# A change to a kernel

A Trainium2 kernel in raw Bass. Each change is traced through the code before it is run; then its result is given, and at the end why.

## The inputs

From the reference program:

~~~python
D_MODEL = 1024
BATCH = 1
SEQ = 2048
DEPTH = 1
CHUNK = 64
N_META = 16
HEAD_DIM = 64
N_Q_HEADS = 16
N_KV_HEADS = 2
Q_PER_KV = N_Q_HEADS // N_KV_HEADS
ATTN_WIDTH = N_Q_HEADS * HEAD_DIM
KV_WIDTH = N_KV_HEADS * HEAD_DIM
WINDOW = 128
WINDOW_CHUNKS = WINDOW // CHUNK
ROT_DIM = HEAD_DIM // 4
ROPE_THETA = 500000.0
POOL_WINDOWS = (2, 4, 8, 16)
N_POOL_GROUPS = len(POOL_WINDOWS)
POOL_WIDTH = D_MODEL
POOL_GROUP_DIM = POOL_WIDTH // N_POOL_GROUPS
MIX_WIDTH = ATTN_WIDTH + POOL_WIDTH
SPLIT_SIZES = (ATTN_WIDTH, KV_WIDTH, KV_WIDTH, ATTN_WIDTH, POOL_WIDTH, POOL_WIDTH)
IN_WIDTH = sum(SPLIT_SIZES)
SPLIT_POINTS = tuple(int(s) for s in np.cumsum(SPLIT_SIZES)[:-1])
EPS = 1e-6
NEG_INF = -1e30
kernel_name = "hymba_swa_sink_pool_hybrid"
_drawn_inputs = setup_inputs
def setup_inputs(seed: int = 0) -> dict:
    key = jax.random.key(seed)
    ks = jax.random.split(key, 9)
    f32 = jnp.float32
    x = jax.random.normal(ks[0], (BATCH, SEQ, D_MODEL), f32)
    meta_tokens = jax.random.normal(ks[1], (N_META, D_MODEL), f32)
    norm_gain = 1.0 + 0.02 * jax.random.normal(ks[2], (DEPTH, D_MODEL), f32)
    w_in = jax.random.normal(ks[3], (DEPTH, D_MODEL, IN_WIDTH), f32) * (D_MODEL ** -0.5)
    attn_sinks = jax.random.normal(ks[4], (DEPTH, N_Q_HEADS), f32)
    w_pool = jax.random.normal(ks[5], (DEPTH, N_POOL_GROUPS, POOL_GROUP_DIM, POOL_GROUP_DIM), f32) * (POOL_GROUP_DIM ** -0.5)
    pool_scale = 1.0 + 0.1 * jax.random.normal(ks[6], (DEPTH, POOL_WIDTH), f32)
    w_out = jax.random.normal(ks[7], (DEPTH, MIX_WIDTH, D_MODEL), f32) * (MIX_WIDTH ** -0.5)
    final_norm_gain = 1.0 + 0.02 * jax.random.normal(ks[8], (D_MODEL,), f32)
    return {"x": x, "meta_tokens": meta_tokens, "norm_gain": norm_gain, "w_in": w_in,
            "attn_sinks": attn_sinks, "w_pool": w_pool, "pool_scale": pool_scale,
            "w_out": w_out, "final_norm_gain": final_norm_gain}
def setup_inputs(seed=0):
    import zlib
    import numpy as np
    out = dict(_drawn_inputs(seed))
    spreads = {}
    factors = {'meta_tokens': 2.77, 'norm_gain': 5.472, 'attn_sinks': 8.0, 'final_norm_gain': 2.996}
    for name, (base, spread) in spreads.items():
        noise = np.random.default_rng([zlib.crc32(name.encode()), seed]).standard_normal(out[name].shape)
        drawn = base * np.exp(spread * noise) if base else spread * noise
        out[name] = jnp.asarray(drawn.astype(out[name].dtype))
    for name, factor in factors.items():
        out[name] = (out[name] * factor).astype(out[name].dtype)
    return out
~~~

## The kernel

This version passes the check below. Parts that the changes do not touch are left out, as marked.

~~~python
from contextlib import ExitStack
import numpy as np
import concourse.bass as bass
from concourse import mybir
F32 = mybir.dt.float32
F32R = mybir.dt.float32r
ACT = mybir.ActivationFunctionType
ALU = mybir.AluOpType
AXX = mybir.AxisListType.X
P = 128
D = 1024
KT = D // P
SEQ = 2048
META = 16
CH = 64
HD = 64
HALVES = 2
TOK = SEQ // HALVES
NTT = TOK // P
NCH = TOK // CH
TB = 512
NTB = TOK // TB
HT = 8
PT = 8
NG = 4
KEYS = META + 2 * CH
KPITCH = KEYS + META
# ... lines 28 to 31 left out
SCALE = HD ** -0.5
# ... lines 33 to 36 left out
PRODUCTS = 7
# ... lines 38 to 41 left out
TPG = NTT // TG
C_ADDS = PRODUCTS * TPG
# ... lines 44 to 55 left out
def build(nc, x, meta, wa, wu, wb, wp, wq, gain_n, gain_f, consts, ident_d, rot, rot_meta, out):
# ... lines 57 to 62 left out
    with ctx:
# ... lines 64 to 73 left out
        zh, zh_at = place("zh", [P, NTT, KT, P], F32R)
        zl, zl_at = place("zl", [P, NTT, KT, P], F32R)
        rows_in = [at(offset + 4 * TPG * D, name, [P, TPG, NTB, TB]) for name, offset in (("rows0", zh_at), ("rows1", zl_at))]
# ... lines 77 to 87 left out
        rows = [[rows_in[0][:, t, :, :] for t in range(TPG)], [gates[:, NTB * t:NTB * (t + 1), 0:TB] for t in range(TPG)]]
        gainf1 = gates[:, HT - NTB:HT, TB:2 * TB]
# ... lines 90 to 100 left out
        junk = at(pool_at + 12288, "junk", [P, D])
# ... lines 102 to 119 left out
        vtok, vtok_at = place("vtok", [P, NTT, P])
# ... lines 121 to 131 left out
        stat, _ = place("stat", [P, 72])
# ... lines 133 to 137 left out
        mprod, _ = place("mprod", [P, 2 * P])
        assert cursor[0] <= 229344, cursor[0]
        sinks, pscale = cst[:, 10:18], cst[:, 18:26]
        wh, wl = wsplit[:, :, 0, :], wsplit[:, :, 1, :]
        mx, negm, sarg, esink = (stat[:, 8 * i:8 * i + 8] for i in range(4))
        den, dsum, rden, pgate = (stat[:, 8 * i:8 * i + 8] for i in range(4, 8))
        f_ss, f_sd, f_rs = (stat[:, 8 * i:8 * i + 4] for i in range(3))
# ... lines 145 to 150 stand in the diff
        PTB, PTM = (SPARE, OB), PB[0]
        def sem(name):
            return ctx.enter_context(nc.semaphore(name))
        x_last, x_part = sem("x_last"), sem("x_part")
        ident_in = sem("ident_in")
        const_in = sem("const_in")
        meta_in = sem("meta_in")
        gn_first, gn_in = sem("gn_first"), sem("gn_in")
        gf_in = sem("gf_in")
# ... lines 160 to 164 left out
        out_last = sem("out_last")
# ... lines 166 to 180 left out
        o_done, o_gate = sem("o_done"), sem("o_gate")
        ks_in = sem("ks_in")
        vw_in = sem("vw_in")
        u_in, u_sum, u_pool, u_halo = (sem("u_" + n) for n in ("in", "sum", "pool", "halo"))
        gs_hi, gs_lo, gs_first = sem("gs_hi"), sem("gs_lo"), sem("gs_first")
        c_done, h_add, r_copy = sem("c_done"), sem("h_add"), sem("r_copy")
        t_in, t_step, wt_out = sem("t_in"), sem("t_step"), sem("wt_out")
# ... lines 188 to 193 stand in the diff
        cu_in = [sem(f"cu_in{i}") for i in range(4)]
        cp_in = [sem(f"cp_in{i}") for i in range(2)]
        cu_hi, cu_lo, cp_hi, cp_lo = sem("cu_hi"), sem("cu_lo"), sem("cp_hi"), sem("cp_lo")
        cm_done, cm_sb = sem("cm_done"), sem("cm_sb")
        wc_out = [sem(f"wc_out{i}") for i in range(2)]
        p_gate = sem("p_gate")
# ... lines 200 to 213 left out
        def quarter(z, tokens, rows):
            return z[:, 4 * tokens:4 * tokens + 4, 4 * rows:4 * rows + 4, :]
# ... lines 216 to 239 left out
        def queries(j, half):
            return qk[:, half * NCH // 2:(half + 1) * NCH // 2, 1 + j, :]
# ... lines 242 to 249 left out
        ANEW = [True, True, False, True, False, False, False]
        def c_bank(p, t):
            return ps[:, BANK[p] + t, :]
        def step_done(eng, h, s):
# ... lines 254 to 256 left out
            else:
                eng.wait_ge(c_done, C_ADDS * h + TPG * (p + 1))
# ... lines 259 to 288 left out
        def _(sp):
            def load(b, slot, src, size=1024, slot_first=False):
                if not slot_first:
                    sp.wait_ge(w_lo, b - 1)
                sp.dma_start(wraw[:, slot, 0:size], src).then_inc(w_in[slot], 16)
            def load_pool(g):
                if g >= 2:
                    sp.wait_ge(cp_lo, g - 1)
                sp.dma_start(cpraw[:, g % 2, :], wp[g]).then_inc(cp_in[g % 2], 16)
                for ct in range(2):
                    i = 2 * g + ct
                    if i >= 4:
                        sp.wait_ge(cu_lo, i - 3)
                    sp.dma_start(curaw[:, i % 4, :], wu[g, ct]).then_inc(cu_in[i % 4], 16)
            load_pool(0)
            load_pool(1)
            for t in range(2):
                sp.dma_start(xr[:, t, :], x[0, t]).then_inc(x_first[t], 16)
            sp.dma_start(gainn[:, :], gain_n).then_inc(gn_first, 16)
            load_pool(2)
            load_pool(3)
            for t in range(2, 4):
                sp.dma_start(xr[:, t, :], x[0, t]).then_inc(x_first[t], 16)
            load(0, 0, wa[0], slot_first=True)
            load(1, 1, wa[1], slot_first=True)
            for h in range(HALVES):
# ... lines 315 to 317 left out
                def gates_out(j):
                    sp.wait_ge(pb_free[0], FREES * h + j + 1 + CREDIT)
                    sp.wait_ge(pb_free[1], FREES * h + j + 1 + CREDIT)
                    sp.dma_start(gd[j], gstage[:, :]).then_inc(g_out, 16)
# ... lines 322 to 325 left out
                def gates_back(c):
                    cols = slice(4 * CH * c, 4 * CH * (c + 1))
                    sp.dma_start(gates[:, 0:HT - 1, cols], gd[:, :, cols].rearrange("j p t -> p j t")).then_inc(g_back, 16)
                for i in range(1, 1 + PAIR0):
# ... lines 330 to 333 left out
                    if i == 1:
                        sp.wait_ge(z_hi, NTT * (h + 1))
                        sp.wait_ge(z_lo, NTT * (h + 1))
                        for part, z in enumerate((zh, zl)):
                            sp.dma_start(za[part].rearrange("p t (k c) -> p t k c", c=P), quarter(z, 1, 0).bitcast(F32)).then_inc(za_out, 16)
                for b in range(NBLK):
                    sp.wait_ge(w_lo, block_s(h, b) - 1)
                    for half, (jj, prod) in enumerate(STREAM[2 * b:2 * b + 2]):
                        if prod > 3:
                            sums_out(sp, jj)
                        sp.dma_start(wraw[:, b % 2, half * TB:half * TB + TB], weight_of(PAIR0 + jj, prod)).then_inc(ws_in[b % 2], 16)
                    gates_behind(b)
                if h == 0:
                    composed(sp)
# ... lines 348 to 350 left out
                sp.wait_ge(g_out, 16 * (HT - 1) * (h + 1))
                sp.wait_ge(x_done, NPROD * h + place_of(HT - 1, 6) + 1)
                gates_back(0)
                sp.wait_ge(x_done, NPROD * h + place_of(HT - 1, 5) + 1)
                for part, z in enumerate((zh, zl)):
                    sp.dma_start(quarter(z, 1, 0).bitcast(F32), za[part].rearrange("p t (k c) -> p t k c", c=P)).then_inc(za_back, 16)
# ... lines 357 to 361 left out
                with sp.Fori(1, NG) as g:
                    for r in range(2):
                        load(block_b(h, g, r), r, wc[g, r])
                    for r in range(2):
                        load(block_b(h, g, 2 + r), r, wb[g, r])
                for p, (_, w_src) in enumerate(FACTORS):
                    if h == 0 and p == 2:
                        sp.wait_ge(wt_out, 16 * 2 * KT)
# ... lines 370 to 383 stand in the diff
            gp = nc.gpsimd
            gp.memset(warm[:, :].bitcast(F32), 0.0).then_inc(zero_r, 1)
            gp.dma_start(ident[:, :], ident_d).then_inc(ident_in, 16)
            gp.dma_start(cst[:, :], consts).then_inc(const_in, 16)
            gp.dma_start(rotm[:, :, :], rot_meta).then_inc(const_in, 16)
            gp.dma_start(meta_rows[:, :], meta).then_inc(meta_in, 16)
            gp.memset(kw[:, :], 0.0).then_inc(s_done, CREDIT)
            gp.memset(vw[:, 0, :], 0.0).then_inc(o_gate, CREDIT)
            gp.memset(vw[:, 1, :], 0.0).then_inc(o_done, CREDIT)
            def load_tables(h):
                gp.dma_start(cos_t[:, :], rot[h, 0]).then_inc(rot_tab, 16)
                gp.dma_start(sin_t[:, :], rot[h, 1]).then_inc(rot_tab, 16)
            def store_row(h, tg, t):
                pool.wait_ge(f_out, NTT * h + TPG * tg + t + 1)
                gp.dma_start(out[h, TPG * (1 - tg) + t].rearrange("p (b n) -> p b n", n=TB), rows[tg][t]).then_inc(out_done[tg], 16)
            def store_product(g):
                pool.wait_ge(cm_sb, 2 * g + 2)
                for dt in range(2):
                    gp.dma_start(wc[g, dt], cout[:, g % 2, dt, :]).then_inc(wc_out[g % 2], 16)
            def load_rows(h, t):
                pool.wait_ge(z_t, NTT * h + t - 4 + 1)
                gp.dma_start(xr[:, t - 4, :], x[h, t]).then_inc(x_in[t - 4], 16)
            FIRST, EARLY = 4, 2
            def weights_in(i):
# ... lines 408 to 410 left out
                for tile in range(2):
                    gp.dma_start(qk[:, NCH // 2 * tile:NCH // 2 * (tile + 1), slot, :],
                                 chunks(wa[2 + 2 * (PAIR0 + i // 2) + tile])[:, i % 2:NCH:2, :]).then_inc(ta_in[slot], 16)
            def weights_sum(i):
# ... lines 415 to 417 left out
                for k, (o, a, b) in enumerate(((b11, b12, b11), (b12, b22, b12), (b22, b22, b11), (b21, b21, b22))):
                    gp.tensor_tensor(o, a, b, ALU.subtract).then_inc(ta_step, 1)
                    pool.wait_ge(ta_step, 4 * i + k + 1)
                gp.dma_start(chunks(wat[i // 2].rearrange("p q n -> p (q n)"))[:, i % 2:2 * NCH:2, :], qk[:, :, slot, :]).then_inc(ta_out[slot], 16)
# ... lines 422 to 424 left out
            for h in range(HALVES):
# ... lines 426 to 432 left out
                else:
                    for t in range(4, NTT):
# ... lines 435 to 445 left out
                def times_cos(r):
                    settle(pool)
                    pool.wait_ge(rot_sw, r + 1)
                    gp.tensor_tensor(rotsrc[:, :], rotsrc[:, :], cos_t[:, :], ALU.mult).then_inc(rot_cos, 1)
                times_cos((1 + HT) * h)
                if h == 0:
                    pool.wait_ge(km_sw, 1)
                    gp.tensor_tensor(km[:, :], km[:, :], rotm[:, 0, :], ALU.mult).then_inc(km_chain, 1)
                    gp.tensor_tensor(kms[:, :], kms[:, :], rotm[:, 1, :], ALU.mult).then_inc(km_chain, 1)
                    pool.wait_ge(km_chain, 2)
                    gp.tensor_tensor(km[:, :], km[:, :], kms[:, :], ALU.add).then_inc(km_chain, 1)
# ... lines 457 to 459 left out
                    for end in (slice(0, META), slice(KPITCH - META, KPITCH)):
                        gp.tensor_copy(kw[:, end], km[:, :]).then_inc(km_done, 1)
                    pool.wait_ge(m_ev, 2)
                    for kv in range(2):
                        last = gp.tensor_tensor(vmm[:, META * kv:META * kv + META], vm[:, :], cst[:, kv:kv + 1].to_broadcast([P, META]), ALU.mult)
                    last.then_inc(vmm_r, 1)
# ... lines 466 to 468 left out
                def window_keys(pair, slot):
                    settle(pool)
                    pool.wait_ge(s_done, NCH * h + 2 * pair + slot + CREDIT)
                    gp.tensor_copy(kw[:, META + CH * slot:META + CH * slot + CH], qk[:, 2 * pair + slot, 0, :]).then_inc(ks_in, 1)
# ... lines 473 to 477 left out
                def quarters_in(i):
                    if i > 0:
                        pool.wait_ge(wt_out, 16 * i)
                    cols = slice(i % 4 * TB // 2, (i % 4 + 1) * TB // 2)
                    gp.dma_start(tq[:, :, :], wq[:, i // 4, :, cols].rearrange("q p n -> p q n")).then_inc(t_in, 16)
                def quarters_sum(i):
                    b11, b12, b21, b22 = (tq[:, q, :] for q in range(4))
                    pool.wait_ge(t_in, 16 * (i + 1))
                    for k, (o, a, b) in enumerate(((b11, b12, b11), (b12, b22, b12), (b22, b22, b11), (b21, b21, b22))):
                        gp.tensor_tensor(o, a, b, ALU.subtract).then_inc(t_step, 1)
                        pool.wait_ge(t_step, 4 * i + k + 1)
                    cols = slice(i % 4 * TB // 2, (i % 4 + 1) * TB // 2)
                    gp.dma_start(wt[:, i // 4, :, cols].rearrange("q p n -> p q n"), tq[:, :, :]).then_inc(wt_out, 16)
                pool.wait_ge(rot_done, (1 + HT) * (h + 1))
                gp.memset(ubuf[:, 0:PRE - META], 0.0).then_inc(u_halo, 1)
# ... lines 493 to 508 left out
                gp.tensor_tensor(gsl_first[:, :], gates[:, 0, 0:TB], gsh[:, 0, :].bitcast(F32), ALU.subtract).then_inc(gs_first, 1)
# ... lines 510 to 512 left out
                gp.dma_start(gainf[:, :], gain_f).then_inc(gf_in, 16)
                if h + 1 < HALVES:
                    gp.dma_start(gainn[:, :], gain_n).then_inc(gn_in, 16)
                    pool.wait_ge(p_gate, PT * (h + 1))
                    load_tables(h + 1)
                for tg in (1, 0):
                    for t in range(TPG):
                        gp.dma_start(rows_in[tg][:, t, :, :], x[h, TPG * (1 - tg) + t].rearrange("p (b n) -> p b n", n=TB)).then_inc(res_in[tg], 16)
                if h + 1 < HALVES:
                    pool.wait_ge(c_used, C_MID * h + 1)
                    pool.wait_ge(wt_out, 16 * 2 * KT)
                    for t in range(TPG):
# ... lines 525 to 530 stand in the diff
                pool.wait_ge(out_done[tg], 16 * TPG * (HALVES - tg))
        @block.scalar
        def _(act):
            sc = nc.scalar
            def split_hi(h, pos, slot, size=1024, after_a=False):
                if isinstance(pos, tuple):
                    b = block_c(h, *pos)
# ... lines 538 to 542 left out
                sc.activation(wh[:, slot, 0:size], wraw[:, slot, 0:size], ACT.Copy).then_inc(w_hi, 1)
            def square(src, junk, acc):
                return sc.activation(junk, src, ACT.Square, scale=1.0 / 32.0, accum_out=acc)
            def z_head(h, t):
# ... lines 547 to 550 left out
                square(xr[:, t % 4, :], junk[:, :], ssq[:, t % 4:t % 4 + 1]).then_inc(z_ssq, 1)
                act.wait_ge(z_ssq, NTT * h + t + 1)
                sc.activation(std[:, t % 4:t % 4 + 1], ssq[:, t % 4:t % 4 + 1], ACT.Sqrt, bias=epst).then_inc(z_std, 1)
            def z_tail(h, t):
                act.wait_ge(z_t, NTT * h + t + 1)
                sc.activation(zh[:, t, :, :].rearrange("p k t -> p (k t)"),
                              ps[:, z_bank(h, t):z_bank(h, t) + 2, :].rearrange("p b n -> p (b n)"), ACT.Copy).then_inc(z_hi, 1)
            def final_stats(h, t, spill=junk[:, :].rearrange("p (b n) -> p b n", n=TB)):
                k = NTT * h + t
                tg, i = divmod(t, TPG)
                act.wait_ge(h_add, C_ADDS * h + TPG * (5 + tg) + i + 1)
                src, bias = rows[tg][i], epst
                if tg > 0:
                    act.wait_ge(f_bias, h + 1)
                    src, spill, bias = src[:, 1, :], spill[:, 1, :], f_b1[:, i:i + 1]
                square(src, spill, f_ss[:, t % 4:t % 4 + 1]).then_inc(f_ssq, 1)
                act.wait_ge(f_ssq, k + 1)
                sc.activation(f_sd[:, t % 4:t % 4 + 1], f_ss[:, t % 4:t % 4 + 1], ACT.Sqrt, bias=bias).then_inc(f_std, 1)
            def copy_meta(count):
                act.wait_ge(m_prod, count + 1)
                sc.activation(mprod[0:2 * META, :], ps[0:2 * META, SPARE, 0:2 * P], ACT.Copy).then_inc(m_sb, 1)
            def turned_hi(g):
                for ct in range(2):
# ... lines 574 to 577 left out
                    sc.activation(cuh[:, i % 4, :], curaw[:, i % 4, :], ACT.Copy).then_inc(cu_hi, 1)
            def copy_product(g, parts=range(2)):
                if g >= 2:
                    act.wait_ge(wc_out[g % 2], 16 * 2 * (g // 2))
                for part in parts:
                    act.wait_ge(cm_done, 2 * g + part + 1)
                    sc.activation(cout[:, g % 2, :, part * TB:part * TB + TB].rearrange("p d (k c) -> p k d c", c=P),
                                  ps[:, 2 * part:2 * part + 2, :].rearrange("p b (j d c) -> p (b j) d c", d=2, c=P),
                                  ACT.Copy).then_inc(cm_sb, 1)
            for h in range(HALVES):
                if h == 0:
                    act.wait_ge(eps_r, 1)
                    sc.activation(f_sd[:, 3:4], epst, ACT.Sqrt)
# ... lines 591 to 613 left out
                def to_rotary(h, a, r):
                    for tb in range(NTB):
# ... lines 616 to 618 left out
                        i = sc.activation(rotsrc[:, tb * TB:tb * TB + TB], ps[:, PB[tb], :], ACT.Copy)
# ... lines 620 to 694 left out
                for q, (jj, prod) in enumerate(STREAM):
                    j = PAIR0 + jj
                    if prod in (7, 1, 6):
# ... lines 698 to 700 left out
                        there = z_keep(j) if prod == 7 else queries(j, 0 if prod == 1 else 1)
# ... lines 702 to 704 left out
                    if prod in (5, 3):
# ... lines 706 to 715 left out
                        src = gate_tile_at(h, j)[:, tb * TB:tb * TB + TB] if prod == 5 or j + 1 == HT else s_bank(j, prod)
                        sc.activation(wsum[:, tb * TB:tb * TB + TB], src, ACT.Tanh, scale=0.5).then_inc(tanh_r, 1)
# ... lines 718 to 722 left out
                def exponents(n):
                    act.wait_ge(s_negm, n + 1)
                    for kv in range(2):
                        for u in range(4):
                            i = sc.activation(probs[:, u, kv * KEYS:kv * KEYS + KEYS], score_tile(u, kv), ACT.Exp,
                                              bias=negm[:, 4 * kv + u:4 * kv + u + 1], scale=SCALE,
                                              accum_out=den[:, 4 * kv + u:4 * kv + u + 1])
                            if kv == 0 and u == 1:
                                act.wait_ge(s_sarg, n + 1)
                                sc.activation(esink, sarg, ACT.Exp)
# ... lines 733 to 736 left out
                def attend_group(g, last):
                    for sub in range(4):
                        n = NCH * h + 4 * g + sub
                        def copy_out(tb):
                            if sub < 2:
# ... lines 742 to 744 left out
                                sc.activation(ubuf[:, PRE + tb * TB:PRE + tb * TB + TB], ps[:, PB[tb], :], ACT.Copy).then_inc(u_in, 1)
# ... lines 746 to 755 left out
                        sc.activation(vw[lo_p:hi_p, :, :], vtok[lo_p:hi_p, 2 * g + sub // 2, :].rearrange("p (k d) -> p k d", k=2),
                                      ACT.Copy).then_inc(vw_in, 1)
                        if last and sub == 3:
                            act.wait_ge(o_gate, NCH * h + NCH // TG + CREDIT)
                            for k in range(2):
                                sc.activation(gsh[:, k, :], gate_half[0][:, k, :], ACT.Copy).then_inc(gs_hi, 1)
                        act.wait_ge(t_done, n + 1)
                        for kv in range(2):
                            sc.activation(pt[:, kv, :], ps[:, PTB[kv], :], ACT.Copy).then_inc(pt_hi, 1)
                        for u in range(4):
                            i = sc.activation(ptm[0:32, u * P:u * P + P], ps[32 * u:32 * u + 32, PTM, 0:P], ACT.Copy)
                        i.then_inc(pt_hi, 1)
                        act.wait_ge(pt_hi, 4 * n + 3)
                        sc.activation(ptm[64:96, :], ptm[0:32, :].bitcast(F32), ACT.Copy).then_inc(pt_hi, 1)
                        copy_out(1)
                        if not (last and sub == 3):
# ... lines 772 to 776 left out
                def gated_hi(s):
# ... lines 778 to 782 left out
                    sc.activation(gsh[:, s % 4, :], FACTORS[p][0][:, k, :], ACT.Copy).then_inc(gs_hi, 1)
# ... lines 784 to 788 left out
                for s in range(C_STEPS):
# ... lines 790 to 792 left out
                    elif s % 2 == 0 and h + 1 < HALVES:
# ... lines 794 to 797 left out
                    if p == 4 and k % 2 == 1:
                        t = k // 2
                        act.wait_ge(h_add, C_ADDS * h + TPG + t + 1)
                        act.wait_ge(sum4, KT * h + NTB * t + 1)
                        act.wait_ge(gs_lo, (C_STEPS - 1) * h + 2 * KT + NTB * t)
                        sc.activation(rows[1][t][:, 0, :], rows_in[1][:, t, 0, :], ACT.Copy).then_inc(r_copy, 1)
                        square(rows_in[1][:, t, 0, :], junk[:, 0:TB], f_s1[:, t:t + 1]).then_inc(f_early, 1)
                        act.wait_ge(f_early, TPG * h + t + 1)
                    if p == 5 and k < 4 and h + 1 < HALVES:
# ... lines 807 to 814 stand in the diff
            def split_lo(b, slot, size=1024):
                dve.wait_ge(w_hi, b + 1)
                ve.tensor_tensor(wl[:, slot, 0:size], wraw[:, slot, 0:size], wh[:, slot, 0:size].bitcast(F32), ALU.subtract).then_inc(w_lo, 1)
            def hold():
                ve.memset(small[:, 13:14], 0.0)
            for tb in range(NTB):
                ve.memset(small[:, 14 + tb:15 + tb], 0.0).then_inc(pb_free[tb], CREDIT)
            ve.memset(epst, EPS).then_inc(eps_r, 1)
            def z_head(h, t):
                i = t % 4
                dve.wait_ge(z_std, NTT * h + t + 1)
                ve.reciprocal(rstd[:, i:i + 1], std[:, i:i + 1]).then_inc(z_rstd, 1)
                dve.wait_ge(z_rstd, NTT * h + t + 1)
                ve.scalar_tensor_tensor(xr[:, i, :], xr[:, i, :], rstd[:, i:i + 1], gainn[:, :], ALU.mult, ALU.mult).then_inc(z_norm, 1)
            def z_tail(h, t):
                dve.wait_ge(z_hi, NTT * h + t + 1)
# ... lines 831 to 833 left out
            def final_rows(h, t, parts=(slice(0, NTB),)):
                k = NTT * h + t
                i = t % 4
                dve.wait_ge(f_std, k + 1)
                ve.reciprocal(f_rs[:, i:i + 1], f_sd[:, i:i + 1]).then_inc(f_rstd, 1)
                dve.wait_ge(f_rstd, k + 1)
                row = rows[t // TPG][t % TPG]
                gain = (gainf[:, :].rearrange("p (b n) -> p b n", n=TB), gainf1)[t // TPG]
                if t == TPG:
                    dve.wait_ge(gf_in, 32 * (h + 1))
                for part in parts:
                    ve.scalar_tensor_tensor(row[:, part, :], row[:, part, :], f_rs[:, i:i + 1], gain[:, part, :], ALU.mult, ALU.mult).then_inc(f_out, 1)
# ... lines 846 to 875 left out
            for h in range(HALVES):
# ... lines 877 to 880 left out
                def swap(r):
# ... lines 882 to 885 left out
                    ve.tensor_tensor(swapped[:, :], swapped[:, :], sin_t[:, :], ALU.mult).then_inc(rot_sin, 1)
                def times_cos(r):
                    dve.wait_ge(rot_sw, r + 1)
                    ve.tensor_tensor(rotsrc[:, :], rotsrc[:, :], cos_t[:, :], ALU.mult).then_inc(rot_cos, 1)
                def rotate(r, dst):
# ... lines 891 to 893 left out
                    ve.tensor_tensor(dst, rotsrc[:, :].rearrange("p (c t) -> p c t", t=CH),
                                     swapped[:, :].rearrange("p (c t) -> p c t", t=CH), ALU.add).then_inc(rot_done, 1)
                def meta_sum(dst, count):
                    dve.wait_ge(m_done, count + 1)
                    ve.tensor_reduce(dst, ps[:, SPARE, 2 * P:2 * P + 2 * META].rearrange("p (l t) -> p t l", l=2), AXX, ALU.add).then_inc(m_ev, 1)
                def silu(dst, use, count, tb):
                    dve.wait_ge(tanh_r, count)
                    ve.scalar_tensor_tensor(dst, wsum[:, tb * TB:tb * TB + TB], 1.0, ps[:, PB[tb], :], ALU.add, ALU.mult).then_inc(pb_free[tb], 1)
# ... lines 902 to 988 left out
                for q, (jj, prod) in enumerate(STREAM):
                    j = PAIR0 + jj
                    r = (1 + HT) * h + 1 + j
                    if prod in (2, 4):
                        half = prod // 4
# ... lines 994 to 1040 left out
                def attend_group(g, last):
                    for sub in range(4):
# ... lines 1043 to 1061 left out
                        for half in range(2):
                            heads = slice(4 * half, 4 * half + 4)
                            dve.wait_ge(s_exp, 2 * n + half + 1)
                            ve.tensor_tensor(dsum[:, heads], den[:, heads], esink[:, heads], ALU.add).then_inc(d_sum, 1)
                            dve.wait_ge(d_sum, 2 * n + half + 1)
                            ve.reciprocal(rden[:, heads], dsum[:, heads]).then_inc(d_rcp, 1)
                            dve.wait_ge(d_rcp, 2 * n + half + 1)
                            pr, at_meta = probs[:, :, half * KPITCH:half * KPITCH + 2 * CH], META0 + META * half
                            ve.tensor_tensor(pmeta[:, :, half, :], probs[:, :, at_meta:at_meta + META],
                                             rden[:, heads].unsqueeze(2).to_broadcast([P, 4, META]), ALU.mult)
                            ve.tensor_tensor(pr, pr, rden[:, heads].unsqueeze(2).to_broadcast([P, 4, 2 * CH]), ALU.mult).then_inc(p_ready, 1)
# ... lines 1073 to 1085 left out
                        if not (last and sub == 3):
                            maxima(n + 1)
                        gate_tile(1)
                        if last and sub == 3:
# ... lines 1090 to 1096 left out
                        ve.scalar_tensor_tensor(gslice, ps[:, OB, :].rearrange("p (j t) -> p j t", t=CH), 0.5, gslice, ALU.mult, ALU.mult).then_inc(o_gate, 1)
                        if sub >= 2:
# ... lines 1099 to 1101 left out
                            ve.scalar_tensor_tensor(gates[:, HT + i, :], pooled[:, sub - 2, :], stat[:, bass.ds(56 + i, 1)],
                                                    gates[:, HT + i, :], ALU.mult, ALU.mult).then_inc(p_gate, 1)
# ... lines 1104 to 1111 left out
                def add_rows(p, t):
                    dve.wait_ge(c_done, C_ADDS * h + TPG * p + t + 1)
                    for tg, dh in GOES[p]:
                        there = rows_in[tg][:, t, dh, :]
                        ve.tensor_tensor(rows[1][t][:, 1, :] if p == 6 else there, c_bank(p, t), there, ALU.add).then_inc(h_add, 1)
                gated_lo(2)
                for s in range(C_STEPS):
                    b = s // 2 + 1
                    if s % 2 == 0 and (b < C_BLOCKS or h + 1 < HALVES):
# ... lines 1121 to 1124 left out
                    if p == 0:
# ... lines 1126 to 1129 left out
                        ve.tensor_tensor(asum[:, k, :], gate_half[2][:, k, :], gate_half[3][:, k, :], ALU.add).then_inc(sum1, 1)
# ... lines 1131 to 1146 left out
                    if p == 5 and k < 4 and h + 1 < HALVES:
                        if k == 0:
                            dve.wait_ge(gn_in, 16 * (h + 1))
                        z_head(h + 1, k)
                    if p == 6 and k == 2:
                        dve.wait_ge(f_early, TPG * (h + 1))
                        dve.wait_ge(r_copy, TPG * (h + 1))
                        ve.tensor_tensor(f_b1, f_s1, epst.to_broadcast([P, TPG]), ALU.add).then_inc(f_bias, 1)
                    if p == 6 and 2 <= k < 2 + TPG:
# ... lines 1156 to 1166 stand in the diff
            def rhs_z(z, tb, k):
                return z[:, tb * (TB // P):(tb + 1) * (TB // P), k, :]
            def project_k0():
                pe.wait_ge(w_hi, block_a(h, 0) + 1)
                for pair in range(2):
                    cols = slice(2 * P * pair, 2 * P * (pair + 1))
                    pe.wait_ge(z_hi, NTT * h + 2 * pair + 2)
                    for k in range(KT):
                        te.matmul(ps[:, 0, cols], wh[:, 0, k * P:k * P + P], zh[:, 2 * pair:2 * pair + 2, k, :], start=pair == 0 and k == 0, stop=False)
                pe.wait_ge(w_lo, block_a(h, 0) + 1)
                for k in range(KT):
                    te.matmul(ps[:, 0, :], wl[:, 0, k * P:k * P + P], rhs_z(zh, 0, k), start=False, stop=False)
                pe.wait_ge(z_lo, NTT * h + 4)
                for k in range(KT):
                    last = te.matmul(ps[:, 0, :], wh[:, 0, k * P:k * P + P], rhs_z(zl, 0, k), start=False, stop=k == KT - 1)
                last.then_inc(pb_done[0], 1)
            def project(slot, tb, k0, k1, bank=None):
                bank = tb if bank is None else bank
                for k in range(k0, k1):
                    w_h, w_l = wh[:, slot, k * P:k * P + P], wl[:, slot, k * P:k * P + P]
                    te.matmul(ps[:, PB[bank], :], w_h, rhs_z(zh, tb, k), start=k == 0, stop=False)
                    te.matmul(ps[:, PB[bank], :], w_h, rhs_z(zl, tb, k), start=False, stop=False)
                    last = te.matmul(ps[:, PB[bank], :], w_l, rhs_z(zh, tb, k), start=False, stop=k == KT - 1)
                if k1 == KT:
                    last.then_inc(pb_done[bank], 1)
                return last
            def project_meta(slot):
                for k in range(KT):
                    last = te.matmul(ps[0:2 * META, SPARE, 0:2 * P], zm[:, k, :, :].rearrange("p l t -> p (l t)"),
                                     wsplit[:, slot, :, k * P:k * P + P], start=k == 0, stop=k == KT - 1)
                last.then_inc(m_prod, 1)
            def turn_meta(count):
                pe.wait_ge(m_sb, count + 1)
                for l in range(2):
                    last = te.matmul(ps[:, SPARE, 2 * P:2 * P + 2 * META], mprod[0:2 * META, l * P:l * P + P],
                                     ident[0:2 * META, 0:2 * META], start=l == 0, stop=l == 1)
                last.then_inc(m_done, 1)
            def z_transpose(h, t):
                pe.wait_ge(z_norm, NTT * h + t + 1)
# ... lines 1206 to 1209 left out
                elif t > 3:
                    pe.wait_ge(z_lo, NTT * h + t - 2)
                    if h == 0:
                        pe.wait_ge(cm_sb, 2 * NG)
                    elif t < 6:
                        pe.wait_ge(z_lo, NTT * h + t - 1)
                elif t == 3:
                    pe.wait_ge(z_lo, NTT * h + 1)
                elif h > 0:
                    pe.wait_ge(h_add, C_ADDS * h - (TPG if t < 2 else 0))
                for k in range(KT):
                    last = te.transpose(ps[:, z_bank(h, t) + k // 4, (k % 4) * P:(k % 4) * P + P], xr[:, t % 4, k * P:k * P + P], ident[:, :])
                last.then_inc(z_t, 1)
            pe.wait_ge(zero_r, 1)
            with pe.Fori(0, WARM // 4):
                for _ in range(4):
                    te.matmul(ps[:, SPARE, 0:KPITCH], warm[:, 0:P], warm[:, :], start=True, stop=True)
            pe.wait_ge(ident_in, 16)
            def product(g):
                pe.wait_ge(cp_lo, g + 1)
                for part in range(2):
                    if g > 0:
                        pe.wait_ge(cm_sb, 2 * (g - 1) + part + 1)
                    for ct in range(2):
                        i = 2 * g + ct
                        if part == 0:
                            pe.wait_ge(cu_lo, i + 1)
                        m_h, m_l = (w[:, g % 2, ct * 2 * P:(ct + 1) * 2 * P] for w in (cph, cpl))
                        for k in range(4 * part, 4 * part + 4):
                            u_h, u_l = (w[:, i % 4, k * P:k * P + P] for w in (cuh, cul))
                            po = ps[:, k // 2, k % 2 * 2 * P:(k % 2 + 1) * 2 * P]
                            te.matmul(po, u_h, m_h, start=ct == 0 and k % 2 == 0, stop=False)
                            te.matmul(po, u_h, m_l, start=False, stop=False)
                            last = te.matmul(po, u_l, m_h, start=False, stop=ct == 1 and k % 2 == 1)
                    last.then_inc(cm_done, 1)
            for h in range(HALVES):
# ... lines 1246 to 1274 left out
                if h == 0:
                    pe.wait_ge(zm_step, 4)
                    for k in range(KT):
                        last = te.transpose(ps[:, SPARE, k * META:k * META + META], meta_rows[:, k * P:k * P + P], ident[0:META, 0:META])
# ... lines 1279 to 1298 left out
                for m in range(NTT):
                    last = te.transpose(ps[:, m // 4, (m % 4) * P:(m % 4) * P + P], wsum[:, m * P:m * P + P], ident[:, :])
# ... lines 1301 to 1319 left out
                for q, (jj, prod) in enumerate(STREAM):
# ... lines 1321 to 1338 left out
                    for k in range(4):
                        at_w = (q % 2 * 4 + k) * P
                        w_h, w_l = wh[:, q // 2 % 2, at_w:at_w + P], wl[:, q // 2 % 2, at_w:at_w + P]
                        te.matmul(bank, w_h, z_h[:, :, k, :], start=anew and k == 0, stop=False, skip_group_check=True)
                        te.matmul(bank, w_h, z_l[:, :, k, :], start=False, stop=False, skip_group_check=True)
                        last = te.matmul(bank, w_l, z_h[:, :, k, :], start=False, stop=k == 3, skip_group_check=True)
                    last.then_inc(x_done, 1)
# ... lines 1346 to 1348 left out
                def scores(n, c):
                    pe.wait_ge(ks_in, n + 1)
                    for u in range(4):
                        for kv in range(2):
                            rows_kv = slice(kv * HD, kv * HD + HD)
                            window = slice(META * (1 - kv), META * (1 - kv) + KEYS)
                            last = te.matmul(score_tile(u, kv), qk[rows_kv, c, 1 + 2 * u:3 + 2 * u, :].rearrange("p j t -> p (j t)"),
                                             kw[rows_kv, window], start=True, stop=True)
                    last.then_inc(s_done, 1)
                for tb in range(NTB):
                    pe.wait_ge(pb_free[tb], FREES * h + HT - 1 + CREDIT)
                def attend_group(g, last_group):
                    for sub in range(4):
# ... lines 1362 to 1391 left out
                        def transposes(kv):
                            for u in range(4):
                                last = te.transpose(ps[:, PTB[kv], u * P:u * P + P], probs[:, u, kv * KPITCH:kv * KPITCH + 2 * CH], ident[:, :])
                            return last
# ... lines 1396 to 1402 left out
                        te.transpose(ps[:, PTM, 0:P], pmeta[:, :, :, :].rearrange("p u k t -> p (u k t)"), ident[:, :])
# ... lines 1404 to 1411 left out
                        pe.wait_ge(vw_in, n + 1)
                        ob = ps[:, OB, :]
                        for kv in range(2):
                            te.matmul(ps[kv * HD:kv * HD + HD, OB, :], vw[:, kv, :], pt[:, kv, :], start=True, stop=False)
                        if very_last:
                            project(slot, 1, KT - 1, KT)
                        pe.wait_ge(pt_lo, n + 1)
# ... lines 1419 to 1427 stand in the diff
                    else:
                        pe.wait_ge(gs_lo, (C_STEPS - 1) * h + s)
                    for t in ts:
                        if k == 0 and p == 1 and t == 0:
                            pe.wait_ge(o_gate, NCH * (h + 1) + CREDIT)
                        elif k == 0 and p == 1 and t == PB[0] - BANK[1]:
                            for tb in range(NTB):
                                pe.wait_ge(pb_free[tb], FREES * (h + 1) + CREDIT)
                        elif k == 0 and p > 1:
                            pe.wait_ge(h_add, C_ADDS * h + TPG * (p - 2) + t + 1)
# ... lines 1438 to 1446 stand in the diff
                        last.then_inc(c_used, 1)
# ... lines 1448 to 1457 stand in the diff
    inv = (np.float32(500000.0) ** (-np.arange(half, dtype=np.float32) * np.float32(2.0 / (HD // 4)))).astype(np.float32)
    ang = np.arange(META + SEQ, dtype=np.float32)[None, :] * inv[:, None]
    cos, sin = np.cos(ang).astype(np.float32), np.sin(ang).astype(np.float32)
    c = np.ones((HD, META + SEQ), np.float32)
    s = np.zeros((HD, META + SEQ), np.float32)
    c[0:half], c[half:2 * half] = cos, cos
    s[0:half], s[half:2 * half] = -sin, sin
    return np.concatenate([c, c]), np.concatenate([s, s])
def kernel(x, meta_tokens, norm_gain, w_in, attn_sinks, w_pool, pool_scale, w_out, final_norm_gain):
# ... lines 1467 to 1473 left out
    def tiles(cols):
        t = w[:, np.stack(cols)]
        return np.ascontiguousarray(t.reshape(KT, P, len(cols), P).transpose(2, 1, 0, 3).reshape(len(cols), P, KT * P))
    cols = [np.arange(k0, k0 + P), np.arange(v0, v0 + P)]
    for j in range(HT):
        cols += [q0 + pairs[j], g0 + pairs[j]]
    wa = tiles(cols)
    cols = []
    for g in range(NG):
        cols += [np.arange(p0 + (2 * g + i) * P, p0 + (2 * g + i + 1) * P) for i in range(2)]
    wb = tiles(cols).reshape(NG, 2, P, KT * P)
    wu = np.ascontiguousarray(w[:, u0:p0].T.reshape(NG, 2, P, D))
    wp = np.ascontiguousarray(np.asarray(w_pool)[0].reshape(NG, 2, P, 2 * P).transpose(0, 2, 1, 3).reshape(NG, P, 4 * P))
    rows = np.concatenate(pairs + [HT * P + np.arange(PT * P)])
    wq = np.asarray(w_out)[0][rows].reshape(2, KT // 2, 2, P, 2, TB).transpose(0, 4, 1, 3, 2, 5).reshape(4, KT // 2, P, 2 * TB)
# ... lines 1489 to 1500 left out
    rot = np.stack([np.stack([t[:, META + h * TOK:META + (h + 1) * TOK] for t in (cos, sin)]) for h in range(HALVES)])
    rot_meta = np.stack([cos[:, :META], sin[:, :META]], axis=1)
    arrays = {
        "x": np.asarray(x)[0].reshape(HALVES, NTT, P, D),
# ... lines 1505 to 1516 left out
    out = nc.dram_tensor("out_y", (HALVES, NTT, P, D), F32, kind="ExternalOutput").ap()
# ... lines 1518 to 1520 left out
~~~

## The check

Each version is built for the chip and then run in the instruction-level simulator with its race detector on. The run must end, and the outputs must be finite and agree with the reference within bounds. A version can fail by a data race, a semaphore race, a deadlock, NaN or inf, wrong values, a read of memory that it has not written, or a refusal by the build. The simulator fills memory that was never written with NaN and refuses most reads of bytes that still belong to an earlier tile.

## Change 1, to the kernel above

~~~diff
--- before.py
+++ after.py
@@ -145,6 +145,7 @@
         ssq, std, rstd = small[:, 0:4], small[:, 4:8], small[:, 8:12]
         epst = small[:, 12:13]
         f_s1, f_b1 = stat[:, 4:8], stat[:, 12:16]
+        f_p1 = stat[:, 24:25]
         nsinks = stat[:, 64:72]
         ps = ctx.enter_context(nc.psum_tensor("ps", [P, 8, TB], F32))
         OB, SPARE, PB = 4, 5, (6, 7)
@@ -188,6 +189,7 @@
         sum1, sum2, sum3, sum4 = (sem(f"sum{i}") for i in range(1, 5))
         f_ssq, f_std, f_rstd, f_out = sem("f_ssq"), sem("f_std"), sem("f_rstd"), sem("f_out")
         f_early, f_bias = sem("f_early"), sem("f_bias")
+        f_part, f_gain, f_last = sem("f_part"), sem("f_gain"), sem("f_last")
         zero_r = sem("zero_r")
         eps_r = sem("eps_r")
         psc_r = sem("psc_r")
@@ -370,14 +372,16 @@
                     for i in range(KT // 2):
                         load(block_c(h, KT // 2 * p + i), i % 2, w_src[i])
             for t in range(TPG):
-                sp.wait_ge(f_out, NTT * (HALVES - 1) + TPG + t + 1)
+                if t + 1 < TPG:
+                    sp.wait_ge(f_out, NTT * (HALVES - 1) + TPG + t + 1)
                 there = out[HALVES - 1, t].rearrange("p (b n) -> p b n", n=TB)
                 if t + 1 < TPG:
                     sp.dma_start(there, rows[1][t]).then_inc(out_last, 16)
                 else:
+                    sp.wait_ge(f_out, NTT * HALVES)
+                    sp.dma_start(there[:, 1, :], rows[1][t][:, 1, :]).then_inc(out_last, 16)
+                    sp.wait_ge(f_last, 1)
                     sp.dma_start(there[:, 0, :], rows[1][t][:, 0, :]).then_inc(out_last, 16)
-                    sp.wait_ge(f_out, NTT * HALVES + 1)
-                    sp.dma_start(there[:, 1, :], rows[1][t][:, 1, :]).then_inc(out_last, 16)
             sp.wait_ge(out_last, 16 * (TPG + 1))
         @block.gpsimd
         def _(pool):
@@ -525,6 +529,10 @@
                         gp.dma_start(xr[:, t, :], x[h + 1, t]).then_inc(x_in[t], 16)
                 pool.wait_ge(gs_lo, (C_STEPS - 1) * h + 4 * KT - 1)
                 gp.dma_start(gainf1, gain_f.rearrange("p (b n) -> p b n", n=TB)).then_inc(gf_in, 16)
+                if h + 1 == HALVES:
+                    pool.wait_ge(f_bias, HALVES)
+                    pool.wait_ge(gf_in, 32 * HALVES)
+                    gp.tensor_tensor(rows[1][TPG - 1][:, 0, :], rows[1][TPG - 1][:, 0, :], gainf1[:, 0, :], ALU.mult).then_inc(f_gain, 1)
                 for t in range(TPG):
                     store_row(h, 0, t)
             for tg in range(TG):
@@ -807,8 +815,21 @@
                         z_head(h + 1, k)
                     if p == 6 and 1 <= k < 1 + TPG:
                         final_stats(h, k - 1)
-            for t in range(TPG, NTT):
+            for t in range(TPG, NTT - 1):
                 final_stats(HALVES - 1, t)
+            src, spill = rows[1][TPG - 1][:, 1, :], junk[:, TB:2 * TB]
+            act.wait_ge(h_add, C_ADDS * HALVES)
+            sc.activation(spill[:, 0:TB // 2], src[:, 0:TB // 2], ACT.Square, scale=1.0 / 32.0, accum_out=f_p1).then_inc(f_ssq, 1)
+            act.wait_ge(f_ssq, NTT * HALVES)
+            sc.activation(f_p1, f_p1, ACT.Identity, bias=f_b1[:, 3:4]).then_inc(f_part, 1)
+            act.wait_ge(h_add, C_ADDS * HALVES + 1)
+            sc.activation(spill[:, TB // 2:TB], src[:, TB // 2:TB], ACT.Square, scale=1.0 / 32.0, accum_out=f_ss[:, 3:4]).then_inc(f_ssq, 1)
+            act.wait_ge(f_part, 1)
+            act.wait_ge(f_ssq, NTT * HALVES + 1)
+            sc.activation(f_sd[:, 3:4], f_ss[:, 3:4], ACT.Sqrt, bias=f_p1).then_inc(f_std, 1)
+            act.wait_ge(f_gain, 1)
+            act.wait_ge(f_rstd, NTT * HALVES)
+            sc.activation(rows[1][TPG - 1][:, 0, :], rows[1][TPG - 1][:, 0, :], ACT.Copy, scale=f_rs[:, 3:4]).then_inc(f_last, 1)
         @block.vector
         def _(dve):
             ve = nc.vector
@@ -1156,11 +1177,20 @@
                         if k == 2:
                             dve.wait_ge(gf_in, 32 * h + 16)
                         final_rows(h, k - 2)
-                for t in range(TPG):
+                for t in range(TPG if h + 1 < HALVES else TPG - 1):
                     add_rows(PRODUCTS - 1, t)
                     if h + 1 == HALVES and t > 0:
                         final_rows(h, TPG + t - 1)
-            final_rows(HALVES - 1, NTT - 1, parts=(0, 1))
+            t = TPG - 1
+            for part in range(2):
+                cols = slice(part * TB // 2, (part + 1) * TB // 2)
+                dve.wait_ge(c_done, C_ADDS * (HALVES - 1) + TPG * (PRODUCTS - 1) + t + part + 1)
+                ve.tensor_tensor(rows[1][t][:, 1, cols], c_bank(PRODUCTS - 1, t)[:, cols], rows_in[1][:, t, 1, cols], ALU.add).then_inc(h_add, 1)
+            final_rows(HALVES - 1, NTT - 2)
+            dve.wait_ge(f_std, NTT * HALVES)
+            ve.reciprocal(f_rs[:, 3:4], f_sd[:, 3:4]).then_inc(f_rstd, 1)
+            dve.wait_ge(f_rstd, NTT * HALVES)
+            ve.scalar_tensor_tensor(rows[1][t][:, 1, :], rows[1][t][:, 1, :], f_rs[:, 3:4], gainf1[:, 1, :], ALU.mult, ALU.mult).then_inc(f_out, 1)
         @block.tensor
         def _(pe):
             te = nc.tensor
@@ -1419,9 +1449,9 @@
                         te.matmul(ob, vmeta[0:96, :], ptm[0:96, :], start=False, stop=True).then_inc(o_done, 1)
                 for g in range(NG):
                     attend_group(g, g == NG - 1)
-                def step(s, ts=range(TPG)):
+                def step(s, ts=range(TPG), c0=0, c1=TB):
                     p, k = divmod(s, KT)
-                    slot, half = s // 2 % 2, slice(s % 2 * TB, s % 2 * TB + TB)
+                    slot, half = s // 2 % 2, slice(s % 2 * TB + c0, s % 2 * TB + c1)
                     pe.wait_ge(w_lo, block_c(h, s // 2) + 1)
                     if s == 0:
                         pe.wait_ge(gs_first, h + 1)
@@ -1438,9 +1468,9 @@
                         low = gsl_first if s == 0 else gsl[:, s % 4, :]
                         g_h, g_l = gsh[:, s % 4, t * P:t * P + P], low[:, t * P:t * P + P]
                         w_h, w_l = wh[:, slot, half], wl[:, slot, half]
-                        te.matmul(c_bank(p, t), g_h, w_h, start=ANEW[p] and k == 0, stop=False, skip_group_check=True)
-                        te.matmul(c_bank(p, t), g_h, w_l, start=False, stop=False, skip_group_check=True)
-                        last = te.matmul(c_bank(p, t), g_l, w_h, start=False, stop=k == KT - 1, skip_group_check=True)
+                        te.matmul(c_bank(p, t)[:, c0:c1], g_h, w_h, start=ANEW[p] and k == 0, stop=False, skip_group_check=True)
+                        te.matmul(c_bank(p, t)[:, c0:c1], g_h, w_l, start=False, stop=False, skip_group_check=True)
+                        last = te.matmul(c_bank(p, t)[:, c0:c1], g_l, w_h, start=False, stop=k == KT - 1, skip_group_check=True)
                         if k == KT - 1:
                             last.then_inc(c_done, 1)
                     if k < KT - 1:
@@ -1448,10 +1478,14 @@
                 for s in range(C_STEPS - 4):
                     step(s)
                 S = C_STEPS
-                last_steps = [((S - 4, S - 3), (0, 1)), ((S - 2, S - 1), (0,)), ((S - 2, S - 1), (1,)), (range(S - 4, S), (2,)), (range(S - 4, S), (3,))]
+                last_steps = [((S - 4, S - 3), (0, 1)), ((S - 2, S - 1), (0,)), ((S - 2, S - 1), (1,)), (range(S - 4, S), (2,))]
                 for steps, ts in [(range(S - 4, S), range(TPG))] if h + 1 < HALVES else last_steps:
                     for s in steps:
                         step(s, ts)
+                if h + 1 == HALVES:
+                    for c0 in (0, TB // 2):
+                        for s in range(S - 4, S):
+                            step(s, (TPG - 1,), c0, c0 + TB // 2)
 _INS = ["x", "meta", "wa", "wu", "wb", "wp", "wq", "gain_n", "gain_f", "consts", "ident", "rot", "rot_meta"]
 def rotary_tables():
     half = HD // 4 // 2
~~~

### Trace

1. The hunks in order.
 - Names: `f_p1 = stat[:, 24:25]`; new semaphores `f_part`, `f_gain`, `f_last`.
 - SP tail: row 3's store is in two pieces. The column-1 piece waits on `f_out` 16, the column-0 piece on `f_last`.
 - GpSimd: in h=1 it multiplies `rows[1][3][:, 0, :]` by `gainf1[:, 0, :]`, then increments `f_gain`.
 - ScalarE tail: statistics of tile 7 in two 256-column pieces, then a scaled Copy of column half 0.
 - VectorE tail: the add of row 3 in two pieces, then reciprocal and scaling.
 - TensorE: `step` gains `c0, c1`. For t=3 in h=1, steps S-4..S-1 run on columns 0:256, then again on 256:512 of `c_bank(6, 3)`.

2. Do the counts of `c_done` agree? `C_ADDS` = 7*4 = 28. At k=7 of product 6 in h=1, t=0,1,2 bring `c_done` to 28+24+3 = 55. The first column pass adds one (56) and the second another (57). VectorE waits on 28+24+3+part+1, which is 56 and then 57. Each value is reached by TensorE's increments in its own order. Nothing comes after them to be disturbed.

3. Does `h_add` follow? After `add_rows(6, 2)` it stands at 55; the pieces make 56 and 57. ScalarE waits on `C_ADDS * HALVES` = 56 before the first square and 57 before the second. Each piece is read after its own add.

4. Statistics counts: `final_stats` for t=4,5,6 of h=1 leaves `f_ssq` at 15. The first partial square makes 16, which `NTT * HALVES` awaits, and the second makes 17, also awaited. `f_std` stands at 15 and the last Sqrt makes 16. `f_rstd` becomes 16 through `final_rows(1, 6)` (15) and the explicit reciprocal. `f_out`: 12 after tile group 0, then 13, 14, 15, and 16 at the end. SP asks for 13, 14, 15, 16. `out_last` receives 3+2 increments of 16 and the final wait is 16*5. All match.

5. Is `f_p1` free and right? Column 24 is the first column of `esink` (24..31). Its last reader is the `dsum` add in the attention. VectorE runs that before any of its product adds, and `h_add` 56 follows it. The Identity adds `f_b1[:, 3:4]`, the squares of column half 0 plus epsilon. `f_b1` is ready, because `final_stats` of t=4 waited on `f_bias` 2. The Sqrt then takes `f_ss` + `f_p1`, which is both quarters, the other half row and epsilon. ScalarE waits on `f_part` and `f_ssq` before reading them. The value is right.

6. GpSimd's multiply: `rows[1][3][:, 0, :]` is `gates[:, 6, 0:512]`, and `gainf1[:, 0, :]` is `gates[:, 6, 512:1024]`. Is the copy from `rows_in` there? VectorE increments `f_bias` only after `r_copy` 8, and GpSimd waits on `f_bias` 2. `gf_in` reaches 64 with two loads of 16 per half, and `pool.wait_ge(gf_in, 32 * HALVES)` asks for 64. The operands are SBUF, legal for GpSimd. `f_bias` precedes the h=1 calls of `final_rows`, so no wait cycle forms with the stores that follow. ScalarE's Copy waits on `f_gain` and on `f_rstd` 16, and SP's DMA on `f_last`. That chain closes.

7. VectorE's order: `add_rows(6,0)`, `add_rows(6,1)`, `final_rows(4)`, `add_rows(6,2)`, `final_rows(5)`, both pieces, `final_rows(6)`, then the last scaling. ScalarE's tile 6 needs `h_add` 55 only and tile 7 needs 57, neither behind a later VectorE result. No deadlock.

8. Do the column passes accumulate properly? `start=ANEW[p] and k == 0` is False here (k is 4..7, ANEW[6] False), so no bits are cleared. The weight slice is `s % 2 * TB + c0` up to `s % 2 * TB + c1`, the columns that match the output. `gsh` slots s % 4 and both weight slots still hold steps S-4..S-1. The extra `c_used` increments come at the very end of h=1; its left-out waits cannot be traced here.

9. What happens in the bank of `c_bank(6, 3)` between the passes? The first pass ends with `last.then_inc(c_done, 1)` (56). TensorE goes straight on to `step(S - 4, (3,), 256, 512)`. Its waits are on `w_lo` and `gs_lo`, met already. The `h_add` wait stands under `k == 0`, and k is 4, so it does not apply. TensorE therefore issues 4 steps * 3 matmuls into columns 256:512 of the same bank, on all 128 partitions.

10. Meanwhile VectorE passes `dve.wait_ge(c_done, ... + t + part + 1)` at 56 and reads `c_bank(PRODUCTS - 1, t)[:, cols]`, columns 0:256 of that bank. Could something hold either side? VectorE would have to wait for 57, which it does only for part 1. TensorE would have to wait for `h_add` 56, and no printed line does. The bytes are disjoint, but the bank and all four quadrants are shared. The Trainium skill's PSUM page states that a TensorE write with a VectorE read in one bank and quadrant collides even at disjoint columns, and that semaphores must guard by bank, not address.

11. Can the two fall together in time? The second pass is 12 matmuls of 256 columns, about 107 ns each when warm, so about 1.3 µs. The read is a 256-column add released by the first pass. VectorE may be late by `final_rows(5)`, but that is timing and not an order. The older tail finished each bank before its `c_done`: t=0, 1, 2, 3 are separate banks, so reading bank t beside writes to bank t+1 was clean. This change is the first printed place where one bank is read in part while still being filled.

12. Weighing: counts, values, aliasing and the DMA tail close. The fault left is the unordered VectorE read of columns 0:256 against TensorE writes of columns 256:512 in one PSUM bank. No semaphore excludes it, and the handoff invites the overlap. The forecast is a PSUM bank conflict reported as a data race; the remaining doubt is whether the detector counts disjoint columns of one bank.

Verdict before the run: it fails with a data race (chance of passing: 24 in 100).

### Result

The version failed with a data race.

~~~text
PsumBankConflict: PSUM bank conflict (core 0): DVE READ(ps) and the earlier PE WRITE(ps) both use PSUM bank 3, partitions 0-31, and nothing orders them: the earlier instruction is PE instruction #5629 and engine DVE is only synchronized with PE instructions through #5617.
Prior Instruction I-11807 :  PE Matmult out=[dt.float32@ps_set+1792:[[4096, 128], [1, 256]]] in=[dt.float32r@wsplit_70_set+2816:[[4096, 128], [1, 256]], dt.float32r@gsl_54_set+1920:[[2048, 128], [1, 128]]] start_tensor_calc=False stop_tensor_calc=True tile_size=(128, 128) tile_position=(0, 0)  update:S[c_done]++1
Current Instruction I-5278 : DVE TensorTensor wait:S[c_done]>=56 out=[dt.float32@gates_all_62_set+7168:[[16384, 128], [1, 256]]] in=[dt.float32@ps_set+1536:[[4096, 128], [1, 256]], dt.float32@rows1_52_set+3584:[[4096, 128], [1, 256]]] op=AluOpType.add  update:S[h_add]++1
~~~

## Trying a fix

Steps 9 to 11 found it. Bank 3 is `c_bank(6, 3)`; PE #5617 ends the first pass, #5629 is the twelfth matmul after it, on columns 256:512, and the DVE add holds only `c_done` 56. TensorE must wait for `h_add` 56 between passes, which keeps the split add; making VectorE wait for 57 would lose it.

~~~diff
--- before.py
+++ after.py
@@ -1485,4 +1485,6 @@
                 if h + 1 == HALVES:
                     for c0 in (0, TB // 2):
+                        if c0 > 0:
+                            pe.wait_ge(h_add, C_ADDS * HALVES)
                         for s in range(S - 4, S):
                             step(s, (TPG - 1,), c0, c0 + TB // 2)
~~~

`h_add` reaches 56 only with the add of columns 0:256, so that read ends before TensorE writes 256:512; the second add still waits for `c_done` 57. No cycle appears: the first add and `final_rows` of tile 5 before it need nothing from the second pass. Increment 57 follows the wait through `c_done`. The remaining doubt is a second fault in the statistics tail or the GpSimd multiply, whose printed waits look complete. Chance of passing: 88 in 100.

The patched version passed the check.

The pass confirms that `pe.wait_ge(h_add, C_ADDS * HALVES)` cures the fault without a wait cycle; the patched version was not run on a chip. That 56 falls on the first piece's add rests on `GOES`, whose definition is left out. Given up is the overlap of the second pass with that add; the first square may still run beside it. Making the first add wait for `c_done` 57 is the other place.

## Why change 1 failed

The rule is the Trainium skill's PSUM page: two engines in one bank and quadrant at once collide, disjoint columns included, raising `PSUM_COLLISION` and mostly giving the reader wrong data. Before the change one pass filled all 512 columns before `c_done` 56, so the count meant that the bank was finished. A chip would be harmed whenever the accesses overlap (not run).

The trace in hindsight. The forecast was right, and steps 9 and 10 decided it. Step 3, and the `h_add` 55 of step 7, rest on `GOES`, whose definition is left out; step 8 leaves open the `c_used` waits that are not printed. The patched version passed with those counts unchanged. The result settles the doubt of step 12: the detector does count disjoint columns of one bank. Step 11's overlap time is an estimate, and no run shows it.

To carry over. When a matmul output is split by columns so that a reader can start early, check whether the later columns go to the same PSUM bank, and order the read against those writes by bank and quadrant, not by columns.
